# A change to a kernel

A Trainium2 kernel in raw Bass. Each change is traced through the code before it is run; then its result is given, and at the end why.

## The inputs

From the reference program:

~~~python
D_MODEL = 1024
BATCH = 1
SEQ = 256
DEPTH = 2
D_MIX = D_MODEL
CONV_W = D_MIX // 4
CONV_K = 31
POOL_W = D_MIX // 4
POOL_WINDOWS = (2, 4, 8, 16)
POOL_G = 4
POOL_GW = POOL_W // POOL_G
HEAD_DIM = 64
ATTN_W = D_MIX // 2
N_HEADS = ATTN_W // HEAD_DIM
IDX_HEADS = 4
IDX_DIM = 64
TOPK_MAX = 256
Q_BLOCK = 128
ROPE_THETA = 10000.0
PLE_DIM = 256
EPS = 1e-6
SPLITS = (CONV_W, CONV_W, CONV_W,
          POOL_W, POOL_W,
          ATTN_W, ATTN_W, ATTN_W, ATTN_W,
          IDX_HEADS * IDX_DIM, IDX_DIM, IDX_HEADS)
D_IN = 3 * CONV_W + 2 * POOL_W + 4 * ATTN_W + IDX_HEADS * IDX_DIM + IDX_DIM + IDX_HEADS
CTX_LEN = 256
GRID_W = 64
NEG_INF = -1e30
GLA_HEADS = 6
GLA_DK = 32
GLA_DV = 64
GLA_LOWRANK = 16
GLA_TAU = 16.0
GLA_CHUNK = 16
ROPE_BASE = 10000.0
SC_WIDTH = 256
SC_GROUPS = 4
NA_HEADS = 6
NA_DH = 64
NA_WIN_ROWS = 8
NA_WIN_COLS = 16
FFN_DIM = 2816
GLA_QK = GLA_HEADS * GLA_DK
GLA_V = GLA_HEADS * GLA_DV
NA_W = NA_HEADS * NA_DH
_drawn_inputs = setup_inputs
def setup_inputs(seed=0):
    out = dict(first_inputs(seed))
    for name, value in second_inputs(seed + 1).items():
        if name != "x":
            out[name + "_2"] = value
    return out
def setup_inputs(seed=0):
    import zlib
    import numpy as np
    out = dict(_drawn_inputs(seed))
    spreads = {}
    factors = {'conv_dw_b': 4.73,
     'conv_ln_b': 8.0,
     'conv_pw_b': 5.814,
     'pool_b': 6.271,
     'gla_wg2_fw_2': 2.916,
     'gla_bg_fw_2': 8.0,
     'gla_wg2_bw_2': 2.872,
     'gla_bg_bw_2': 8.0,
     'gla_norm_g_2': 6.386,
     'sc_conv_b_2': 8.0,
     'na_rpb_2': 64.0,
     'ffn_conv_b_2': 7.119,
     'norm_ffn_g_2': 2.962}
    for name, (base, spread) in spreads.items():
        noise = np.random.default_rng([zlib.crc32(name.encode()), seed]).standard_normal(out[name].shape)
        drawn = base * np.exp(spread * noise) if base else spread * noise
        out[name] = __import__('jax').numpy.asarray(drawn.astype(out[name].dtype))
    for name, factor in factors.items():
        out[name] = (out[name] * factor).astype(out[name].dtype)
    return out
~~~

## The kernel

This version passes the check below. Parts that the changes do not touch are left out, as marked.

~~~python
from contextlib import ExitStack
import numpy as np
import concourse.bass as bass
from concourse import mybir
F32 = mybir.dt.float32
F32R = mybir.dt.float32r
ALU = mybir.AluOpType
ACT = mybir.ActivationFunctionType
AX_X = mybir.AxisListType.X
P = 128
T = 256
TC = 512
TT = T // P
NTOK = TC // P
D = 1024
KS = D // P
DEPTH = 2
UNIT = 1024
EPS = 1e-6
# ... lines 20 to 36 left out
CTX_SUMS_AT = 6
# ... lines 38 to 49 left out
FT = FFN // P
# ... lines 51 to 91 left out
def stream():
    widths, native, beside = [], [], []
    def add(ws, unsplit=False):
# ... lines 95 to 135 left out
def layout(names):
    out, at = {}, 0
    for name, n in names:
# ... lines 139 to 145 stand in the diff
def build(nc, ws, prm, crep, cc, c1, c2, xt, ptin, mat1, wgp, nab, out):
    with ExitStack() as ctx:
        sems = {}
        def S(name):
            if name not in sems:
                sems[name] = ctx.enter_context(nc.semaphore(name))
            return sems[name]
        def sb(stack, name, shape, dt=F32):
            return stack.enter_context(nc.sbuf_tensor(name, shape, dt))
        X = sb(ctx, "X", [P, KS, TC])
# ... lines 156 to 160 left out
        CST = sb(ctx, "CST", [P, NCC])
        PRM = sb(ctx, "PRM", [P, NPC])
        MOD = sb(ctx, "MOD", [P, DEPTH, 48, 2])
        GM = sb(ctx, "GM", [P, KS, 2])
# ... lines 165 to 170 stand in the diff
            return CST[:, a:a + n]
# ... lines 172 to 201 left out
        MS1 = sb(st, "MS1", [P, 4, T])
# ... lines 203 to 220 left out
        GS = sb(mix, "GS", [P, 4, 24])
# ... lines 222 to 245 left out
        TB2 = sb(st, "TB2", [P, KS, TC])
# ... lines 247 to 255 left out
        bank = [ctx.enter_context(nc.psum_tensor(f"bank{i}", [P, 512], F32)) for i in range(8)]
# ... lines 257 to 310 left out
            def nth(self, name, k=1):
                self.seen[name] = self.seen.get(name, 0) + k
                return self.seen[name]
# ... lines 314 to 321 left out
        def ends_pair(it, uc=False):
# ... lines 323 to 416 left out
        def _(pe):
# ... lines 418 to 446 left out
                                           cst("sel")[:, 0:2 * tiles], start=True, stop=True)
# ... lines 448 to 527 left out
            def first_values():
# ... lines 529 to 547 left out
                units = {}
# ... lines 549 to 564 left out
            def half_sums(c, sq):
                b, last = 4 + c, sq.shape[1] - 1
                if b in held:
                    pe.wait_ge(*held[b])
                if c == 0:
# ... lines 570 to 576 stand in the diff
                                               start=(k == 0 and t == 0), stop=(k == last and t == TT - 1))
                ins.then_inc(S("ms_ready"), 1)
                read_by(b, "ms_eps")
            def half_spread(c):
                b = 4 + c
                pe.wait_ge(S("r_tok"), me.nth("r_tok"))
# ... lines 583 to 586 left out
                ins.then_inc(S("r_spread"), 1)
                if c == 1:
                    held[4] = held[5] = (S("t_ready"), me.nth("t_ready", 2 * KS))
            def last_tile_by_halves(slabs, rhs, sq, spread_at):
                units, b0 = [], me.next_tile()
# ... lines 592 to 614 left out
            def pair_by_halves():
# ... lines 616 to 621 left out
                for i, (s, c) in enumerate(HALF_ORDER):
# ... lines 623 to 626 left out
                    given = ("l_split", "x_split")[c]
# ... lines 628 to 638 left out
            def values_by_halves():
                def part(u, c, done, between=None):
                    hi, lo = units[u]
                    given = ("l_split", "x_split")[c]
# ... lines 643 to 660 left out
                units = {}
# ... lines 662 to 681 left out
            def stats_behind(m, n, sq):
                if m < KS - 1:
                    return
# ... lines 685 to 696 stand in the diff
                ins.then_inc(S("ms_ready"), 1)
                read_by(4, "ms_eps")
            def attention(items, score, p, pt_bank, out, uc=False, between=None):
# ... lines 700 to 722 left out
                                ins = nc.tensor.transpose(bank[b][:, c0 + k * P:c0 + (k + 1) * P], p[:, j % 3, e, k * P:(k + 1) * P], cst("ident"))
# ... lines 724 to 761 left out
            def spread_scales(given, done, n=TT):
                pe.wait_ge(S(given), me.nth(given))
                pe.wait_ge(*held[4])
                for t in range(n):
                    ins = nc.tensor.transpose(bank[4][:, t * P:(t + 1) * P], GR[:, 3, t:t + 1].broadcast_to([P, P]), cst("ident"))
                ins.then_inc(S(done), 1)
# ... lines 768 to 883 left out
                        ins = nc.tensor.matmul(bank[b][:, 0:T], cst("ones256"), src[:, k, :], start=(k == 0), stop=(k == 1))
# ... lines 885 to 965 left out
            for l in range(DEPTH):
# ... lines 967 to 1031 left out
                            ins = nc.tensor.transpose(bank[b][:, k * P:(k + 1) * P], KX[:, j, k * P:(k + 1) * P], cst("ident"))
# ... lines 1033 to 1119 left out
                            ins = nc.tensor.matmul(bank[4][:, 6 * i + 2 * k:6 * i + 2 * k + 2], OM[:, k, i * P:(i + 1) * P], cst("blk2"),
                                                   start=True, stop=True)
# ... lines 1122 to 1210 left out
                for m in range(KS):
# ... lines 1212 to 1219 stand in the diff
                for m in range(KS - 1 if uc else KS):
                    fm(FT, n, lambda s: (HHI[:, s, 0:n], HLO[:, s, 0:n]), "wo_freed", "hid_split" if m == 0 else None)
                if uc:
# ... lines 1223 to 1227 left out
        def _(act):
            me = Side(act, "act")
            split = 0
            def A(out, in_, func=ACT.Copy, **kw):
                return nc.scalar.activation(out, in_, func, **kw)
# ... lines 1233 to 1243 left out
            def rest(n=1):
                for _ in range(n):
                    me.u += 1
                    split_to(me.u + AHEAD)
# ... lines 1248 to 1255 left out
            def shift_hi(l, n, shift, rests=()):
                for s in range(KS):
                    if s in rests:
                        rest()
                    for c in range(n // T):
                        w = slice(c * T, (c + 1) * T)
                        act.wait_ge(S("t_ready"), me.nth("t_ready"))
                        A(NHI[:, s, w], TB2[:, s, w], ACT.Identity, bias=MOD[:, l, shift + s, c:c + 1]).then_inc(S("xh_ready"), 1)
            def copy_rows(b, tiles=1):
# ... lines 1265 to 1267 left out
                    act.wait_ge(S("cols_ready"), me.nth("cols_ready"))
# ... lines 1269 to 1282 stand in the diff
                    if i == sq_at:
                        act.wait_ge(S("wo_freed"), me.nth("wo_freed"))
                        A(sq[:, sq.shape[1] - 1, T:TC], X[:, KS - 1, T:TC], ACT.Square).then_inc(S("sq_ready"), 1)
                    if i in rests:
                        rest()
# ... lines 1288 to 1294 stand in the diff
            def residual(n, units, sq, halves=False):
                ring = sq.shape[1]
                for m in range(KS + 2):
                    if halves and m == KS + 1:
# ... lines 1299 to 1311 stand in the diff
                            act.wait_ge(S("sq_used"), 2 * summed[0] + (m - 4) // 2)
                        k = min(KS, ring) - 2 + m - KS
                        A(sq[:, k, 0:n], X[:, m - 2, 0:n], ACT.Square).then_inc(S("sq_ready"), 1)
                summed[0] += 1
                me.tile += KS
            def unscaled_hi(l, s):
                A(NHI[:, s, 0:T], X[:, s, 0:T], ACT.Identity, scale=prm_col(f"norm{l}", s)).then_inc(S("xh_ready"), 1)
            def split_hi(n, src, o, given, slabs=range(KS), first=0):
                for s in slabs:
                    act.wait_ge(S(given), me.nth(given))
# ... lines 1322 to 1351 left out
            for l in range(DEPTH):
                if l == 0:
                    for k in range(KS // 2):
# ... lines 1355 to 1357 left out
# ... lines 1358 to 1364 stand in the diff
                for s in range(KS):
                    if s in (2, 5, 7):
                        rest()
# ... lines 1368 to 1371 left out
                    if s == 0:
                        act.wait_ge(S("r_spread"), l + 1)
                        A(MS1[:, 3, :], bank[4][:, 0:T]).then_inc(S("r_copied"), 1)
                    act.wait_ge(S("t_ready"), me.nth("t_ready"))
                    A(NHI[:, s, T:TC], Y1[:, s, :]).then_inc(S("xh_ready"), 1)
                act.wait_ge(S("r_tok"), me.nth("r_tok"))
# ... lines 1378 to 1399 left out
                def beside(t):
                    if t == 2:
                        for qt in range(TT):
                            act.wait_ge(S("wi_ready"), me.nth("wi_ready"))
                            A(WI[:, qt, :], bank[6 + qt][:, 64:64 + IDXH]).then_inc(S("wi_freed"), 1)
                    if l > 0 and t == 0:
                        act.wait_ge(S("ld_ctx"), 16)
                    if l > 0 and 1 <= t <= 4:
                        A(PL[:, 2 * t - 2:2 * t, :], X[:, 2 * t - 2:2 * t, T:TC], ACT.Square).then_inc(S("csq_ready"), 1)
# ... lines 1409 to 1418 left out
                for t in range(UNDIVIDED):
# ... lines 1420 to 1422 left out
                    A(Z[:, t, :], Z[:, t, :], ACT.Identity, bias=prm_col(f"bin{l}", t)).then_inc(S("z_freed"), 1)
                    beside(t)
                for t in range(UNDIVIDED, NZ1):
# ... lines 1426 to 1430 left out
                    A(Z[:, t, :], bank[t % 4 if t < ATTEND_FROM - 1 else t % 2][:, 0:T], ACT.Identity,
                      bias=prm_col(f"bin{l}", t)).then_inc(S("z_freed"), 1)
# ... lines 1433 to 1435 left out
                    if t == ROW_GROUP_AT - 1:
# ... lines 1437 to 1443 stand in the diff
# ... lines 1444 to 1477 left out
                    if t == 23:
                        act.wait_ge(S("pv_done"), 8 * l + 8)
                        out(1)
# ... lines 1481 to 1487 stand in the diff
# ... lines 1488 to 1516 left out
                for m in range(KS + 2):
# ... lines 1518 to 1527 left out
                    if l > 0 and m < KS:
# ... lines 1529 to 1535 stand in the diff
            me.seen["z_freed"] = NZ1 * DEPTH
            for l in range(DEPTH):
                uc = l < DEPTH - 1
                n = TC if uc else T
                seqs = 2 if uc else 1
# ... lines 1541 to 1658 left out
                for k in range(3):
                    act.wait_ge(S("gpv_done"), me.nth("gpv_done"))
# ... lines 1661 to 1667 stand in the diff
                            A(NHI[:, 3 + k, 0:n], ZB[:, Z2["scx"] + k, 0:n]).then_inc(S("xh_ready"), 1)
# ... lines 1669 to 1679 left out
                softmax(items2(uc), L2, PT2, ST2, 1.0, done2, False, end_of_gated)
# ... lines 1681 to 1687 stand in the diff
                    if p < FT:
                        for w in range(2):
# ... lines 1690 to 1693 left out
                            A(CF[:, w, p % 3, 0:n], bank[me.next_tile()][:, 0:n], ACT.Identity,
                              bias=prm_col(f"fb{l}", j), scale=prm_col(f"fw{l}", 2 * FT + j)).then_inc(S("centre_ready"), 1)
# ... lines 1696 to 1701 left out
                    if p >= 2:
                        act.wait_ge(S("hid_ready"), me.nth("hid_ready"))
# ... lines 1704 to 1710 stand in the diff
            V = nc.vector
# ... lines 1712 to 1722 left out
            def rest(n=1):
                for _ in range(n):
                    me.u += 1
                    split_to(me.u + AHEAD)
# ... lines 1727 to 1743 stand in the diff
                at = min(2 * (m - 5), sq.shape[1] - 2)
                dve.wait_ge(S("sq_ready"), me.nth("sq_ready", 2 if m == KS - 2 else 1))
                if m == KS - 1:
                    dve.wait_ge(S("sq_used"), me.nth("sq_used"))
# ... lines 1748 to 1763 stand in the diff
                V.tensor_tensor(Y1[:, 0:2, :], Y1[:, 0:2, :], Y1[:, 2 * k:2 * k + 2, :], ALU.add).then_inc(S("sq_sum"), 1)
                dve.wait_ge(S("sq_sum"), me.nth("sq_sum"))
            def divide(l, t):
                dve.wait_ge(S("unit_done"), (4 + NZ1 + 2 + 2 * KS) * l + 4 + t + 1)
                V.tensor_tensor(Z[:, t, :], bank[t][:, 0:T], MS1[:, 3, :], ALU.mult).then_inc(S("zr_ready"), 1)
# ... lines 1769 to 1772 left out
            def split_lo(n, src, o, done, slabs=range(KS)):
                for s in slabs:
                    dve.wait_ge(S("xh_ready"), me.nth("xh_ready"))
                    V.tensor_tensor(NLO[:, s, o:o + n], src[:, s, 0:n], NHI[:, s, o:o + n].bitcast(F32), ALU.subtract).then_inc(S(done), 1)
# ... lines 1777 to 1833 left out
            for l in range(DEPTH):
                if l == 0:
                    dve.wait_ge(S("ld_gain"), 16)
                    for k in range(KS // 2):
# ... lines 1838 to 1840 left out
# ... lines 1841 to 1849 stand in the diff
                    if s in (2, 5, 7):
                        rest()
                    if s == 0:
                        dve.wait_ge(S("r_copied"), l + 1)
                    if s < KS:
                        V.scalar_tensor_tensor(Y1[:, s, :], X[:, s, 0:T], prm_col(f"norm{l}", s), MS1[:, 3, :],
                                               ALU.mult, ALU.mult).then_inc(S("t_ready"), 1)
# ... lines 1857 to 1897 left out
                        V.tensor_tensor(sc, sc, causal, ALU.add).then_inc(S("dve_chain"), 1)
# ... lines 1899 to 1905 left out
                        V.tensor_scalar(MB[:, qt, 0:nk], sc, -2.0e38, -1.0e30, ALU.is_gt, ALU.mult).then_inc(S("dve_chain"), 1)
                        dve.wait_ge(S("dve_chain"), me.nth("dve_chain"))
                        V.tensor_tensor(MB[:, qt, 0:nk], MB[:, qt, 0:nk], causal, ALU.add).then_inc(S("dve_chain"), 1)
# ... lines 1909 to 1951 left out
                for t in range(NZ1):
# ... lines 1953 to 1966 left out
                    if l > 0 and t == CTX_SUMS_AT - 1:
                        dve.wait_ge(S("csq_ready"), KS // 2)
# ... lines 1969 to 1979 stand in the diff
# ... lines 1980 to 2011 left out
                def lows(src, slabs, first):
                    for m in slabs:
                        dve.wait_ge(S("xh_ready"), me.nth("xh_ready"))
# ... lines 2015 to 2023 stand in the diff
# ... lines 2024 to 2031 left out
                if l > 0:
# ... lines 2033 to 2035 left out
                    V.tensor_tensor(GF[:], GM[:, :, 0], prm_col("fin1", 0, KS), ALU.mult).then_inc(S("gf_made"), 1)
# ... lines 2037 to 2053 left out
                for m in range(KS):
                    rest()
                    dve.wait_ge(S("gate_freed"), me.nth("gate_freed"))
                    V.tensor_tensor(PL[:, m, :], PL[:, m, :], SG[:, m % 2, :], ALU.mult).then_inc(S("dve_chain"), 1)
                    dve.wait_ge(S("dve_chain"), me.nth("dve_chain"))
                    V.tensor_tensor(X[:, m, 0:T], X[:, m, 0:T], PL[:, m, :], ALU.add).then_inc(S("x_new"), 1)
# ... lines 2060 to 2070 left out
                    unscaled_lo(1, KS - 1)
# ... lines 2072 to 2083 stand in the diff
            for s in range(KS + 1):
                if s == 6:
                    rest()
                if s < KS:
                    V.scalar_tensor_tensor(TB2[:, s, 0:T], X[:, s, 0:T], GF[:, s:s + 1], bank[4][:, 0:T],
                                           ALU.mult, ALU.mult).then_inc(S("t_ready"), 1)
                if s >= 1:
                    dve.wait_ge(S("xh_ready"), me.nth("xh_ready"))
                    dve.wait_ge(S("t_ready"), me.nth("t_ready"))
# ... lines 2093 to 2097 left out
            def modulate(l, n, gain, shift, scale, rests=()):
                seqs = n // T
                V.scalar_tensor_tensor(GM[:, :, 0:seqs], MOD[:, l, scale:scale + KS, 0:seqs], 1.0, bl(prm_col(gain, 0, KS), seqs),
                                       ALU.add, ALU.mult).then_inc(S("dve_chain"), 1)
                dve.wait_ge(S("dve_chain"), me.nth("dve_chain"))
# ... lines 2103 to 2109 stand in the diff
                    dve.wait_ge(S("xh_ready"), me.nth("xh_ready"))
                    dve.wait_ge(S("t_ready"), me.nth("t_ready"))
                    return V.scalar_tensor_tensor(NLO[:, s, w], TB2[:, s, w], MOD[:, l, shift + s, c:c + 1],
                                                  NHI[:, s, w].bitcast(F32), ALU.add, ALU.subtract)
                for s in range(KS + 1):
# ... lines 2115 to 2118 left out
                    if s >= 1:
                        for c in range(seqs):
# ... lines 2121 to 2126 stand in the diff
                V.scalar_tensor_tensor(X[:, KS - 1, T:TC], bank[6][:, 0:T], MOD[:, l, gate + KS - 1, 1:2], X[:, KS - 1, T:TC],
                                       ALU.mult, ALU.add).then_inc(S("wo_freed"), 1)
            tile_end = [0]
            def modulate_by_halves(l, gain, shift, scale, before, beside_hidden, residual_at, root_at, rests, split_at=None):
                V.scalar_tensor_tensor(GM[:], MOD[:, l, scale:scale + KS, :], 1.0, bl(prm_col(gain, 0, KS), 2),
                                       ALU.add, ALU.mult).then_inc(S("dve_chain"), 1)
                dve.wait_ge(S("dve_chain"), me.nth("dve_chain"))
# ... lines 2134 to 2142 stand in the diff
                                           bank[4 + c][:, 0:T], ALU.mult, ALU.mult).then_inc(S("t_ready"), 1)
                def low(i):
# ... lines 2145 to 2147 left out
                    dve.wait_ge(S("t_ready"), me.nth("t_ready"))
# ... lines 2149 to 2161 left out
                for i in range(2 * KS + 1):
# ... lines 2163 to 2172 left out
                    if i == KS - 2:
                        low(i - 1)
                        dve.wait_ge(S("r_spread"), me.nth("r_spread"))
# ... lines 2176 to 2180 left out
                    if i >= 1:
# ... lines 2182 to 2190 stand in the diff
                                               ALU.mult, ALU.add).then_inc(S("wo_lat"), 1)
                        continue
# ... lines 2193 to 2199 stand in the diff
                        w = slice(c * T, (c + 1) * T)
                        ins = V.scalar_tensor_tensor(X[:, m, w], b[:, w], MOD[:, l, gate + m, c:c + 1], X[:, m, w],
# ... lines 2202 to 2206 left out
            for l in range(DEPTH):
                uc = l < DEPTH - 1
                n = TC if uc else T
                seqs = 2 if uc else 1
                nt = 2 * seqs
# ... lines 2212 to 2227 left out
                    V.tensor_tensor(a, a, x, ALU.mult).then_inc(S("dve_chain"), 1)
                    dve.wait_ge(S("dve_chain"), me.nth("dve_chain"))
                    w = [prm_col(f"scw{l}", 2 * tap + k) for tap in range(3)]
                    V.tensor_scalar(x, a, w[1], prm_col(f"scbias{l}", k), ALU.mult, ALU.add).then_inc(S("dve_chain"), 1)
                    dve.wait_ge(S("dve_chain"), me.nth("dve_chain"))
                    a, y = seq(a, n), seq(x, n)
                    V.scalar_tensor_tensor(y[:, :, 1:], a[:, :, :-1], w[0], y[:, :, 1:], ALU.mult, ALU.add).then_inc(S("dve_chain"), 1)
                    dve.wait_ge(S("dve_chain"), me.nth("dve_chain"))
                    V.scalar_tensor_tensor(y[:, :, :-1], a[:, :, 1:], w[2], y[:, :, :-1], ALU.mult, ALU.add).then_inc(S("dve_chain"), 1)
# ... lines 2237 to 2313 left out
                def masks(i):
# ... lines 2315 to 2325 left out
                    last = across(bank[4][:], 4)
                    V.tensor_tensor(across(two, 2), last[:, :, 0:2, :], mask("maskf", 2), ALU.mult)
                    V.tensor_tensor(across(OM[:, 2, 0:T], 2), last[:, :, 2:4, :], mask("maskb", 2), ALU.mult).then_inc(S("am_read"), 1)
# ... lines 2329 to 2332 left out
                def output(k):
                    z = ZB[:, Z2["r"] + k, 0:n]
# ... lines 2335 to 2343 stand in the diff
                    V.tensor_tensor(z, z, bank[O_BANK[k]][:, 0:n], ALU.mult).then_inc(S("yo_ready"), 1)
# ... lines 2345 to 2397 left out
                for i in range(nt):
                    masks(i)
# ... lines 2400 to 2409 stand in the diff
# ... lines 2410 to 2514 left out
def constants():
    f = np.float32
    cc, c1, c2 = np.zeros((P, NCC), f), np.zeros((P, NC1), f), np.zeros((P, NC2), f)
    def put(arr, table, name, value):
        a, n = table[name]
        arr[:, a:a + n] = value
# ... lines 2521 to 2556 left out
    put(c2, C2, "maskf", i[:, None] <= i[None, :])
    put(c2, C2, "maskb", i[:, None] >= i[None, :])
    v = np.arange(T)
# ... lines 2560 to 2565 stand in the diff
    t = np.arange(T)
# ... lines 2567 to 2572 left out
def kernel(**inp):
# ... lines 2574 to 2579 left out
    def put(units):
        nonlocal at
        for u in units:
            assert u.shape[1] == WIDTHS[at]
            ws[W_AT[at], :, 0:u.shape[1]] = u
            at += 1
# ... lines 2586 to 2659 left out
    cc, c1, c2 = constants()
# ... lines 2661 to 2668 left out
~~~

## The check

Each version is built for the chip and then run in the instruction-level simulator with its race detector on. The run must end, and the outputs must be finite and agree with the reference within bounds. A version can fail by a data race, a semaphore race, a deadlock, NaN or inf, wrong values, a read of memory that it has not written, or a refusal by the build. The simulator fills memory that was never written with NaN and refuses most reads of bytes that still belong to an earlier tile.

## Change 1, to the kernel above

~~~diff
--- before.py
+++ after.py
@@ -139,7 +139,7 @@
         out[name] = (at, n)
         at += n
     return out, at
-CC, NCC = layout([("ident", P), ("ones", P), ("ones256", P), ("blk", P), ("glrone", 1), ("sel", 10), ("qsc", 1), ("blk2", 2)])
+CC, NCC = layout([("ident", P), ("ones", P), ("ones256", P), ("blk", P), ("glrone", 1), ("sel", 10), ("qsc", 1), ("blk2", 2), ("eps", 1)])
 C1, NC1 = layout([("perm", P), ("cos", T), ("sin", T), ("causal", 2 * T), ("win0", 4 * T), ("win1", 4 * P)])
 C2, NC2 = layout([("perm", P), ("cos", T), ("sin", T), ("uf", T), ("ub", T), ("maskf", P), ("maskb", P),
                   ("bd4", T), ("bd2", P)])
@@ -165,6 +165,7 @@
         CV2 = sb(ctx, "CV2", [P, KS, 40])
         ROWS = sb(ctx, "ROWS", [P, 512])
         GR = sb(ctx, "GR", [P, 4, 2 * TT])
+        UNREAD = sb(ctx, "UNREAD", [P, 1])
         PICK = sb(ctx, "PICK", [P, 2 * NTOK - 1])
         def cst(name):
             a, n = CC[name]
@@ -570,7 +571,7 @@
                     pe.wait_ge(S("sq_gathered"), me.nth("sq_gathered"))
                     me.nth("sq_ready", KS // 2)
                 pe.wait_ge(S("sq_ready"), me.nth("sq_ready"))
-                for k in (0, last):
+                for k in (0, last - 1, last):
                     for t in range(TT):
                         ins = nc.tensor.matmul(bank[b][:, 0:TT], sq[:, k, c * T + t * P:c * T + (t + 1) * P],
                                                PICK[:, NTOK - 1 - t:NTOK - 1 - t + TT],
@@ -685,12 +686,11 @@
                 if 4 in held:
                     pe.wait_ge(*held[4])
                 nt, last = n // P, sq.shape[1] - 1
-                for k in (0, last):
+                for k in (0, last - 1, last):
                     if k == 0:
                         pe.wait_ge(S("sq_gathered"), me.nth("sq_gathered"))
                     else:
-                        me.nth("sq_ready", KS // 2)
-                        pe.wait_ge(S("sq_ready"), me.nth("sq_ready"))
+                        pe.wait_ge(S("sq_ready"), me.nth("sq_ready", 1 if k == last else KS // 2))
                     for t in range(nt):
                         ins = nc.tensor.matmul(bank[4][:, 0:nt], sq[:, k, t * P:(t + 1) * P], PICK[:, NTOK - 1 - t:NTOK - 1 - t + nt],
                                                start=(k == 0 and t == 0), stop=(k == last and t == nt - 1))
@@ -1212,8 +1212,13 @@
                     if m > 0:
                         fm(KS, n, rhs, "wo_freed")
                     stats_behind(m, n, SQ2)
-                spread_scales("r_tok", "r_spread", n // P)
-                held[4] = (S("t_ready"), me.nth("t_ready", KS * seqs))
+                spread_scales("r_tok", "r_spread")
+                if uc:
+                    pe.wait_ge(*held[5])
+                    for t in range(TT):
+                        ins = nc.tensor.transpose(bank[5][:, t * P:(t + 1) * P], GR[:, 3, TT + t:TT + t + 1].broadcast_to([P, P]), cst("ident"))
+                    ins.then_inc(S("r_spread"), 1)
+                held[4] = held[5] = (S("t_ready"), me.nth("t_ready", KS * seqs))
                 fm_side_by_side(AHEAD, n, rhs, "up_freed", "x_split")
                 for m in range(AHEAD, 2 * FT):
                     fm(KS, n, rhs, "up_freed")
@@ -1269,14 +1274,16 @@
                 made_rows[0] += 1
                 A(ROWS[:], bank[b][:]).then_inc(S("rows_copied"), 1)
             made_rows = [0]
-            def guess(m, g, given):
+            def guess(m, g, given, bias=0.0):
                 act.wait_ge(S(given), me.nth(given))
-                A(g, m, ACT.Abs_reciprocal_sqrt).then_inc(S("rs_guess"), 1)
+                A(g, m, ACT.Abs_reciprocal_sqrt, bias=bias).then_inc(S("rs_guess"), 1)
+            def load_root_table():
+                A(UNREAD[:], cst("eps"), ACT.Abs_reciprocal_sqrt)
             def squares(n, sq, s, k):
                 A(sq[:, k:k + 2, 0:n], X[:, s:s + 2, 0:n], ACT.Square).then_inc(S("sq_ready"), 1)
             summed = [0]
             def shift_by_halves(l, shift, beside_hidden, sq, sq_at, root_at, rests, split_at=None):
-                guess(GR[:, 0, 0:TT], GR[:, 2, 0:TT], "ms_eps")
+                guess(bank[4][:, 0:TT], GR[:, 2, 0:TT], "ms_ready", cst("eps"))
                 if -1 in rests:
                     rest()
                 for i, (s, c) in enumerate(HALF_ORDER):
@@ -1288,7 +1295,7 @@
                     if i == split_at:
                         split_to(me.u + 1 + AHEAD)
                     if i == root_at:
-                        guess(GR[:, 0, TT:], GR[:, 2, TT:], "ms_eps")
+                        guess(bank[5][:, 0:TT], GR[:, 2, TT:], "ms_ready", cst("eps"))
                     act.wait_ge(S("t_ready"), me.nth("t_ready"))
                     A(NHI[:, s, c * T:(c + 1) * T], scaled_half(s, c, beside_hidden), ACT.Identity,
                       bias=MOD[:, l, shift + s, c:c + 1]).then_inc(S("xh_ready"), 1)
@@ -1299,13 +1306,15 @@
                         act.wait_ge(S("wo_lat"), me.nth("wo_lat"))
                         A(sq[:, ring - 1, 0:T], X[:, KS - 1, 0:T], ACT.Square).then_inc(S("sq_ready"), 1)
                         continue
-                    if m < KS:
-                        rest(1 if halves and m == KS - 1 else units)
                     if m >= 3 and m % 2 == 1 and m < KS:
                         act.wait_ge(S("wo_freed"), me.nth("wo_freed", 2))
                         if m - 3 >= ring:
                             act.wait_ge(S("sq_used"), 2 * summed[0] + (m - 5) // 2)
                         squares(n, sq, m - 3, min(m - 3, ring - 2))
+                    if m < KS:
+                        rest(1 if halves and m == KS - 1 else units)
+                    if m == KS:
+                        load_root_table()
                     if m >= KS:
                         act.wait_ge(S("wo_freed"), me.nth("wo_freed"))
                         if m == KS and m - 2 >= ring:
@@ -1358,7 +1367,9 @@
                         squares(T, Y1, 2 * k, 2 * k)
                         split_to((1, 1, 2, 2)[k])
                 rest(2 if l == 0 else 1)
-                guess(GR[:, 0, 0:TT], GR[:, 2, 0:TT], "ms_eps")
+                if l == 0:
+                    act.wait_ge(S("ld_cst"), 16)
+                guess(bank[4][:, 0:TT], GR[:, 2, 0:TT], "ms_ready", cst("eps"))
                 if l > 0:
                     rest()
                 zb = NZ1 * l
@@ -1437,7 +1448,7 @@
                         copy_rows(5, 2)
                     beside(t)
                     if l > 0 and t == CTX_SUMS_AT + 1:
-                        guess(GR[:, 0, 0:TT], GR[:, 2, 0:TT], "csum_eps")
+                        guess(bank[4][:, 0:TT], GR[:, 2, 0:TT], "csum_ready", cst("eps"))
                     if t == 3:
                         act.wait_ge(S("ki_roped"), l + 1)
                         A(Z[64:P, Z1["kiwi"], :], Z[0:64, Z1["kiwi"], :]).then_inc(S("ki_ready"), 1)
@@ -1481,7 +1492,8 @@
                         silu("cgate", 0, 2)
                 me.seen["pv_done"] = 8 * (l + 1)
                 silu("pgate", 2, 2)
-                guess(MS1[:, 0, :], MS1[:, 2, :], "cvar_eps")
+                act.wait_ge(S("cstat_ready"), me.nth("cstat_ready"))
+                guess(bank[5][:, 0:T], MS1[:, 2, :], "cstat_ready", cst("eps"))
                 def ple(u, tiles):
                     for j in tiles:
                         if j < 3:
@@ -1529,7 +1541,10 @@
                         act.wait_ge(S("tc_ready"), m + 1)
                         A(NHI[:, m, T:TC], TBC[:, m, :], ACT.Identity, bias=MOD[:, 0, SH1 + m, 1:2]).then_inc(S("xh_ready"), 1)
             rest()
+            load_root_table()
+            me.seen["ms_eps"] = DEPTH
             guess(GR[:, 0, :], GR[:, 2, :], "ms_eps")
+            me.nth("ms_ready")
             act.wait_ge(S("x_split"), me.nth("x_split", KS * DEPTH))
             act.wait_ge(S("y_split"), me.nth("y_split", KS * DEPTH))
             act.wait_ge(S("pw_freed"), 2 * DEPTH)
@@ -1661,7 +1676,7 @@
                     A(OM[:, k, 0:n], bank[O_BANK[k]][:, 0:n], ACT.Square).then_inc(S("osq_ready"), 1)
                 def end_of_gated(i):
                     if i == 0:
-                        guess(GS[:, 0, 0:12 * seqs], GS[:, 2, 0:12 * seqs], "oms_eps")
+                        guess(bank[4][:, 0:12 * seqs], GS[:, 2, 0:12 * seqs], "oms_ready", cst("eps"))
                     if i == 1:
                         act.wait_ge(S("sc_ready"), me.nth("sc_ready", 2))
                         for k in range(2):
@@ -1681,7 +1696,7 @@
                 act.wait_ge(S("y_split"), me.nth("y_split", KS))
                 me.from_bank_3()
                 residual(n, 1, SQ2)
-                guess(GR[:, 0, 0:n // P], GR[:, 2, 0:n // P], "ms_eps")
+                guess(bank[4][:, 0:n // P], GR[:, 2, 0:n // P], "ms_ready", cst("eps"))
                 shift_hi(l, n, SH2)
                 act.wait_ge(S("x_split"), me.nth("x_split", KS))
                 for p in range(FT + 2):
@@ -1704,7 +1719,7 @@
                         A(HHI[:, p - 2, 0:n], CF[:, 1, (p - 2) % 3, 0:n]).then_inc(S("hh_ready"), 1)
                 act.wait_ge(S("hid_split"), me.nth("hid_split", 3))
                 residual(n, 3, SQF, uc)
-            guess(GR[:, 0, 0:TT], GR[:, 2, 0:TT], "ms_eps")
+            guess(bank[4][:, 0:TT], GR[:, 2, 0:TT], "ms_ready", cst("eps"))
         @block.vector
         def _(dve):
             me = Side(dve, "dve")
@@ -1727,17 +1742,18 @@
             def unit(n=1):
                 rest(n)
                 dve.wait_ge(S("unit_done"), me.u)
-            def rsqrt(m, g, t, out, done="dve_chain", beside=None):
+            def rsqrt(m, eps, read, g, t, out, done="dve_chain", beside=None):
                 dve.wait_ge(S("rs_guess"), me.nth("rs_guess"))
-                for o, last in ((g, "dve_chain"), (out, done)):
-                    V.scalar_tensor_tensor(t, m, -0.5, g, ALU.mult, ALU.mult).then_inc(S("dve_chain"), 1)
-                    if beside is not None:
-                        beside(o is out)
-                    dve.wait_ge(S("dve_chain"), me.nth("dve_chain"))
-                    V.tensor_tensor(t, t, g, ALU.mult).then_inc(S("dve_chain"), 1)
-                    dve.wait_ge(S("dve_chain"), me.nth("dve_chain"))
-                    V.scalar_tensor_tensor(o, t, 1.5, g, ALU.add, ALU.mult).then_inc(S(last), 1)
-                    dve.wait_ge(S(last), me.nth(last))
+                V.scalar_tensor_tensor(t, m, eps, g, ALU.add, ALU.mult).then_inc(S(read), 1)
+                if beside is not None:
+                    beside(0)
+                dve.wait_ge(S(read), me.nth(read))
+                V.scalar_tensor_tensor(t, t, -0.5, g, ALU.mult, ALU.mult).then_inc(S("dve_chain"), 1)
+                if beside is not None:
+                    beside(1)
+                dve.wait_ge(S("dve_chain"), me.nth("dve_chain"))
+                V.scalar_tensor_tensor(out, t, 1.5, g, ALU.add, ALU.mult).then_inc(S(done), 1)
+                dve.wait_ge(S(done), me.nth(done))
             def add_squares(m, n, sq):
                 if m < KS - 2:
                     return
@@ -1748,16 +1764,11 @@
                 V.tensor_tensor(sq[:, 0:2, 0:n], sq[:, 0:2, 0:n], sq[:, at:at + 2, 0:n], ALU.add).then_inc(S("sq_used"), 1)
                 if m == KS - 1:
                     dve.wait_ge(S("sq_used"), me.nth("sq_used"))
-                    V.tensor_tensor(sq[:, 0, 0:n], sq[:, 0, 0:n], sq[:, 1, 0:n], ALU.add).then_inc(S("dve_chain"), 1)
-                    dve.wait_ge(S("dve_chain"), me.nth("dve_chain"))
-                    dve.wait_ge(S("sq_ready"), me.nth("sq_ready"))
-                    V.tensor_tensor(sq[:, 0, 0:n], sq[:, 0, 0:n], sq[:, sq.shape[1] - 2, 0:n], ALU.add).then_inc(S("sq_gathered"), 1)
-                    me.nth("sq_ready")
+                    V.tensor_tensor(sq[:, 0, 0:n], sq[:, 0, 0:n], sq[:, 1, 0:n], ALU.add).then_inc(S("sq_gathered"), 1)
+                    me.nth("sq_ready", 2)
             def stats(n):
                 nt = n // P
-                dve.wait_ge(S("ms_ready"), me.nth("ms_ready"))
-                V.tensor_scalar(GR[:, 0, 0:nt], bank[4][:, 0:nt], EPS, None, ALU.add).then_inc(S("ms_eps"), 1)
-                rsqrt(*(GR[:, i, 0:nt] for i in (0, 2, 1, 3)), "r_tok")
+                rsqrt(bank[4][:, 0:nt], EPS, "ms_eps", *(GR[:, i, 0:nt] for i in (2, 1, 3)), "r_tok")
                 dve.wait_ge(S("r_spread"), me.nth("r_spread"))
             def gather_squares(k):
                 dve.wait_ge(S("sq_ready"), me.nth("sq_ready", 2 if k == 1 else 1))
@@ -1841,9 +1852,7 @@
                         if k > 0:
                             gather_squares(k)
                 rest(2 if l == 0 else 1)
-                dve.wait_ge(S("ms_ready"), me.nth("ms_ready"))
-                V.tensor_scalar(GR[:, 0, 0:TT], bank[4][:, 0:TT], EPS, None, ALU.add).then_inc(S("ms_eps"), 1)
-                rsqrt(*(GR[:, i, 0:TT] for i in (0, 2, 1, 3)), "r_tok")
+                rsqrt(bank[4][:, 0:TT], EPS, "ms_eps", *(GR[:, i, 0:TT] for i in (2, 1, 3)), "r_tok")
                 if l > 0:
                     rest()
                 for s in range(KS + 1):
@@ -1969,11 +1978,8 @@
                         for n in (4, 2):
                             V.tensor_tensor(PL[:, 0:n, :], PL[:, 0:n, :], PL[:, n:2 * n, :], ALU.add).then_inc(S("csq_sum"), 1)
                             dve.wait_ge(S("csq_sum"), me.nth("csq_sum"))
-                    if l > 0 and t == CTX_SUMS_AT + 1:
-                        dve.wait_ge(S("csum_ready"), 1)
-                        V.tensor_scalar(GR[:, 0, 0:TT], bank[4][:, 0:TT], EPS, None, ALU.add).then_inc(S("csum_eps"), 1)
                     if l > 0 and t == CTX_SUMS_AT + 2:
-                        rsqrt(*(GR[:, i, 0:TT] for i in (0, 2, 1, 3)), "rc_tok")
+                        rsqrt(bank[4][:, 0:TT], EPS, "csum_eps", *(GR[:, i, 0:TT] for i in (2, 1, 3)), "rc_tok")
                     if t == 7:
                         dve.wait_ge(S("glu_ready"), l + 1)
                         dve.wait_ge(S("z_freed"), zb + Z1["val"] + 2)
@@ -2015,9 +2021,8 @@
                         V.tensor_tensor(NLO[:, first + m, 0:T], src[:, m, :], NHI[:, first + m, 0:T].bitcast(F32),
                                         ALU.subtract).then_inc(S("y_split"), 1)
                 split_to(me.u + 1 + AHEAD)
-                dve.wait_ge(S("cstat_ready"), me.nth("cstat_ready"))
-                V.tensor_scalar(MS1[:, 0, :], bank[5][:, 0:T], EPS, None, ALU.add).then_inc(S("cvar_eps"), 1)
-                rsqrt(MS1[:, 0, :], MS1[:, 2, :], MS1[:, 1, :], MS1[:, 3, :])
+                me.nth("cstat_ready")
+                rsqrt(bank[5][:, 0:T], EPS, "cvar_eps", MS1[:, 2, :], MS1[:, 1, :], MS1[:, 3, :])
                 V.tensor_tensor(CV[:], CV[:], bc(MS1[:, 3, :], 2), ALU.mult).then_inc(S("cn_ready"), 1)
                 rest(2)
                 lows(OB, range(4), 4)
@@ -2072,12 +2077,13 @@
                 else:
                     me.nth("sq_ready", KS // 2)
             rest()
-            dve.wait_ge(S("ms_ready"), me.nth("ms_ready"))
+            dve.wait_ge(S("ms_ready"), DEPTH + 1)
             sums = bank[4][:, 0:2 * TT].rearrange("p (t k) -> p t k", k=2)
             V.tensor_scalar(GR[:, 0, TT:], sums[:, :, 0], EPS, None, ALU.add).then_inc(S("dve_chain"), 1)
             dve.wait_ge(S("dve_chain"), me.nth("dve_chain"))
             V.scalar_tensor_tensor(GR[:, 0, 0:TT], GR[:, 0, TT:], EPS, sums[:, :, 1], ALU.mult, ALU.add).then_inc(S("ms_eps"), 1)
-            rsqrt(*(GR[:, i, :] for i in (0, 2, 1, 3)), "r_tok")
+            rsqrt(GR[:, 0, :], 0.0, "dve_chain", *(GR[:, i, :] for i in (2, 1, 3)), "r_tok")
+            me.nth("ms_eps")
             me.seen["r_spread"] = DEPTH + 1
             dve.wait_ge(S("r_spread"), DEPTH + 1)
             me.seen["t_ready"] = KS * DEPTH
@@ -2103,7 +2109,7 @@
                 stats(n)
                 def scaled(s, c):
                     w = slice(c * T, (c + 1) * T)
-                    V.scalar_tensor_tensor(TB2[:, s, w], X[:, s, w], GM[:, s, c:c + 1], bank[4][:, w],
+                    V.scalar_tensor_tensor(TB2[:, s, w], X[:, s, w], GM[:, s, c:c + 1], bank[4 + c][:, 0:T],
                                            ALU.mult, ALU.mult).then_inc(S("t_ready"), 1)
                 def low(s, c):
                     w = slice(c * T, (c + 1) * T)
@@ -2121,6 +2127,8 @@
                             ins = low(s - 1, c)
                         ins.then_inc(S("x_split"), 1)
                     if s < KS and seqs == 2:
+                        if s == 0:
+                            dve.wait_ge(S("r_spread"), me.nth("r_spread"))
                         scaled(s, 1)
             def last_residual(l, gate):
                 dve.wait_ge(S("unit_done"), tile_end[0])
@@ -2134,9 +2142,7 @@
                 me.nth("sq_ready")
                 def root(c, beside=None):
                     g = slice(TT * c, TT * (c + 1))
-                    dve.wait_ge(S("ms_ready"), me.nth("ms_ready"))
-                    V.tensor_scalar(GR[:, 0, g], bank[4 + c][:, 0:TT], EPS, None, ALU.add).then_inc(S("ms_eps"), 1)
-                    rsqrt(*(GR[:, i, g] for i in (0, 2, 1, 3)), "r_tok", beside)
+                    rsqrt(bank[4 + c][:, 0:TT], EPS, "ms_eps", *(GR[:, i, g] for i in (2, 1, 3)), "r_tok", beside)
                 def scaled(i):
                     s, c = HALF_ORDER[i]
                     V.scalar_tensor_tensor(scaled_half(s, c, beside_hidden), X[:, s, c * T:(c + 1) * T], GM[:, s, c:c + 1],
@@ -2182,9 +2188,9 @@
                         low(i - 1)
             def residual(l, n, gate, units, sq, dots=(), halves=False):
                 for m in range(KS):
+                    add_squares(m, n, sq)
                     if halves and m == KS - 1:
                         rest()
-                        add_squares(m, n, sq)
                         tile_end[0] = me.u + units - 1
                         dve.wait_ge(S("lat_made"), me.nth("lat_made"))
                         V.scalar_tensor_tensor(X[:, m, 0:T], bank[me.next_tile()][:, 0:T], MOD[:, l, gate + m, 0:1], X[:, m, 0:T],
@@ -2193,7 +2199,6 @@
                     rest(units)
                     for _ in range(dots[m] if dots else 0):
                         dot()
-                    add_squares(m, n, sq)
                     dve.wait_ge(S("unit_done"), me.u)
                     b = bank[me.next_tile()]
                     for c in range(n // T):
@@ -2335,9 +2340,6 @@
                     dve.wait_ge(S("osq_ready"), me.nth("osq_ready"))
                     V.scalar_tensor_tensor(z, bank[O_BANK[k]][:, 0:n], prm_col(f"glag{l}"), z,
                                            ALU.mult, ALU.mult).then_inc(S("og_read"), 1)
-                def output_eps():
-                    dve.wait_ge(S("oms_ready"), me.nth("oms_ready"))
-                    V.tensor_scalar(GS[:, 0, 0:6 * nt], bank[4][:, 0:6 * nt], EPS, None, ALU.add).then_inc(S("oms_eps"), 1)
                 def output_norm(k):
                     z = ZB[:, Z2["r"] + k, 0:n]
                     dve.wait_ge(S("osc_ready"), me.nth("osc_ready"))
@@ -2400,10 +2402,8 @@
                 for k in range(3):
                     output(k)
                 def end_of_gated(i):
-                    if i == 0:
-                        output_eps()
                     if i == 1:
-                        rsqrt(*(GS[:, j, 0:6 * nt] for j in (0, 2, 1, 3)), "ors_ready")
+                        rsqrt(bank[4][:, 0:6 * nt], EPS, "oms_eps", *(GS[:, j, 0:6 * nt] for j in (2, 1, 3)), "ors_ready")
                     if i == 2:
                         for k in range(3):
                             output_norm(k)
@@ -2560,6 +2560,7 @@
     put(c2, C2, "bd4", i[:, None] // GDK == v[None, :] // GDV)
     put(c2, C2, "bd2", i[:, None] // GDK % 2 == i[None, :] // GDV)
     put(cc, CC, "qsc", np.where(i < 64, GDK ** -0.5, 1.0)[:, None])
+    put(cc, CC, "eps", EPS)
     put(cc, CC, "blk2", (i[:, None] // GDV == np.arange(2)[None, :]) / float(GDV))
     return cc, c1, c2
 def bias_index():
~~~

### Trace

1. The hunks in order.
 - CC gains "eps", one column, so CST grows by 4 bytes.
 - UNREAD [P,1] is new.
 - half_sums and stats_behind multiply over slots (0, last-1, last). The sq_ready counts in stats_behind are regrouped.
 - The FFN scales go to banks 4 and 5, with a second r_spread increment when `uc`.
 - guess takes a bias and now reads PSUM: banks 4 and 5, on ms_ready, csum_ready, cstat_ready and oms_ready.
 - load_root_table is added.
 - ACT residual squares before rest.
 - DVE rsqrt does one Newton step, adds eps itself and signals `read`. The separate eps adds go, except the joint norm's.
 - add_squares no longer adds slab 6, and moves ahead of rest.
 - modulate reads bank 4+c.
 - output_eps goes.
 - cc gets EPS.

2. Constant. `put(cc, CC, "eps", EPS)` fills the column on every partition. cst returns CST[:, a:a+1], a legal [P,1] bias. ACT computes func(scale*in+bias), so the guess is 1/sqrt(m+eps). The first reader is the l=0 guess, behind `act.wait_ge(S("ld_cst"), 16)`. The load itself is in left-out lines. Every later eps read follows that wait on ACT.

3. UNREAD. Several ACT instructions write it and nothing reads it. Could two of these writes race? The Trainium skill's TensorE page gives ACT a strict FIFO queue. Between two calls ACT also waits on DVE and PE results that depend on later ACT increments. No second engine touches the bytes.

4. rsqrt arithmetic: t=(m+eps)*g; t=t*(-0.5)*g; out=(t+1.5)*g. That is one Newton step, and its error is about 1.5 times the square of the guess's relative error. A guess good to 1e-3 leaves about 1.5e-6. The Trainium skill does not give the accuracy of this function. Operands: the first instruction has in0 in PSUM and g in SBUF, so only one PSUM tensor. Waits on `read`, dve_chain and `done` separate the dependent steps.

5. Removed DVE waits on ms_ready. Does DVE still read bank 4 after PE? rsqrt opens with `dve.wait_ge(S("rs_guess"), ...)`, and ACT raises rs_guess only after its own ms_ready wait and bank read. So the order is PE, ACT, DVE, with no two engines in the bank at once. PE's next write waits for ms_eps through `read_by(4, "ms_eps")`, and ms_eps now fires on the DVE read, after both reads.

6. Overwrite of GR[:,2]. ACT used to wait for ms_eps from DVE and now waits for PE only. Can it overwrite g while DVE still reads the previous g? PE waits for r_tok in spread_scales or half_spread before it forms the next sums, and r_tok is the last read of g. rc_tok plays that part for csum. GS has ors_ready by name, though its PE wait is left out.

7. Counts in part 1. ms_ready rises once per layer and once for the joint norm: 3. ACT counts 1 and 2 in guess, then `me.nth("ms_ready")` makes 3. DVE waits for DEPTH+1 = 3 explicitly. ACT sets ms_eps seen to 2 and the joint guess waits for 3. DVE's ms_eps count is 2 from rsqrt plus one nth. The joint rsqrt uses dve_chain as `read`, one increment and one nth. GR[:,0,0:TT] is ordered through rs_guess, because ACT waited for ms_eps 3.

8. Part 2 counts. FFN at l=0 gives one ms_ready, the halves two, FFN at l=1 one, the end one; ACT has one guess for each. In the halves, ACT reads bank 5 for c=1 while DVE may read bank 4, which are different banks.

9. Squares. Per residual ACT raises sq_ready at m=3, 5, 7, 8 and 9: five. Slab 6 goes to min(KS,ring)-2 and slab 7 to the slot after it, which are last-1 and last for a ring of at most 8. PE waits for 4 at last-1 and 5 at last. DVE takes 2 (m=6), 1 (m=7), then nth 2: five. DVE sums slabs 0 to 5 into slot 0, PE adds 6 and 7: eight slabs. In the halves the first wait is for 5, which covers slab 6, and the second for 6.

10. Slot reuse with a ring of 4. The m=7 squares go to slots 2,3 after sq_used 1. Slab 6 goes to slot 2 after sq_used `(8-4)//2` = 2, which is after the second add. A later residual overwrites last-1 only after ACT's guess has waited for ms_ready, so PE's new read is finished. For c=1 the second guess does that. Whether scaled_half's destination could overlap slot last-1 before then is in left-out lines.

11. Reordered residual. Can add_squares ahead of rest deadlock? DVE at m=6 needs sq_ready 2, which is ACT's m=5 squares behind wo_freed 4, DVE's m=3 result. At m=7 it needs ACT's m=7 squares, behind wo_freed 6 (m=5 done) and at most sq_used 1 (m=6 add done). ACT has passed rests 0 to 6 by then, and so has DVE. No cycle forms.

12. FFN scales. With `uc`, PE raises r_spread twice, and DVE waits once in stats and once at s==0 before scaled(0,1). Without `uc` both sides have one, and TT = n//P = 2. Both banks are then held until 16 or 8 t_ready increments. `pe.wait_ge(*held[5])` needs an entry at l=0, before any printed half_spread has run; the cstat use of bank 5 in part 1 suggests one, but the line is left out. Earlier bank 5 readers precede r_tok. Whether the up tiles ever rotate into bank 5 is left out, though the halves already keep scales in banks 4 and 5 beside running tiles.

13. cstat. ACT now counts two per layer, a bare wait and the guess. DVE keeps its last count with `me.nth("cstat_ready")`. The number of PE increments per layer is left out; a mean pass and a variance pass make two.

14. Later signals. csum_eps now rises at t=8 instead of t=7, inside the rsqrt that makes rc_tok; a PE spread on rc_tok waited for that DVE point already. oms_eps moves from item 0 to item 1. PE would hang only if it needs bank 4 between those items on a path DVE waits for, and those lines are left out. ACT's guess at item 0 needs only oms_ready.

15. Weighing. No printed line yields a fault: counts balance, banks are handed PE to ACT to DVE, and slab 6 is counted. The riskiest new access is ACT's read of banks 4 and 5, closed by rs_guess before the DVE read and ms_eps before PE's next write. What remains lies in left-out lines, among it held[5], cstat_ready and the later oms_eps. The forecast is a pass.

Verdict before the run: it passes the check (chance of passing: 70 in 100).

### Result

The version passed the check. It also gave the right result on a Trainium2 chip.

## Why change 1 passed

A near version failed with a data race:

~~~text
PsumBankConflict: PSUM bank conflict (core 0): Activation READ(bank4) and the earlier DVE READ(bank4) both use PSUM bank 4, partitions 0-31, and nothing orders them: the earlier instruction is DVE instruction #21 and engine Activation is only synchronized with DVE instructions through #18.
Prior Instruction I-12317 : DVE TensorScalarPtr wait:S[ms_ready]>=1 out=[dt.float32@GR_set:[[16, 128], [1, 2]]] in=[dt.float32@bank4_set:[[512, 128], [1, 2]], 0.000001] op0=AluOpType.add reverse0=False op1=AluOpType.bypass reverse1=False apply_transpose=False is_tensor_scalar_addr=False is_scalar_tensor_tensor=False is_tensor_tensor_scan=False negate_second_output=False  update:S[ms_eps]++1
[cut]
~~~

From that version to this one (the hunks that bear on the fault; 3 others are left out):

~~~diff
--- before.py
+++ after.py
@@ -1742,11 +1743,11 @@
                 rest(n)
                 dve.wait_ge(S("unit_done"), me.u)
-            def rsqrt(m, g, t, out, done="dve_chain", beside=None):
+            def rsqrt(m, eps, read, g, t, out, done="dve_chain", beside=None):
                 dve.wait_ge(S("rs_guess"), me.nth("rs_guess"))
-                V.scalar_tensor_tensor(t, m, -0.5, g, ALU.mult, ALU.mult).then_inc(S("dve_chain"), 1)
+                V.scalar_tensor_tensor(t, m, eps, g, ALU.add, ALU.mult).then_inc(S(read), 1)
                 if beside is not None:
                     beside(0)
-                dve.wait_ge(S("dve_chain"), me.nth("dve_chain"))
-                V.tensor_tensor(t, t, g, ALU.mult).then_inc(S("dve_chain"), 1)
+                dve.wait_ge(S(read), me.nth(read))
+                V.scalar_tensor_tensor(t, t, -0.5, g, ALU.mult, ALU.mult).then_inc(S("dve_chain"), 1)
                 if beside is not None:
                     beside(1)
@@ -1768,7 +1769,5 @@
             def stats(n):
                 nt = n // P
-                dve.wait_ge(S("ms_ready"), me.nth("ms_ready"))
-                V.tensor_scalar(GR[:, 0, 0:nt], bank[4][:, 0:nt], EPS, None, ALU.add).then_inc(S("ms_eps"), 1)
-                rsqrt(*(GR[:, i, 0:nt] for i in (0, 2, 1, 3)), "r_tok")
+                rsqrt(bank[4][:, 0:nt], EPS, "ms_eps", *(GR[:, i, 0:nt] for i in (2, 1, 3)), "r_tok")
                 dve.wait_ge(S("r_spread"), me.nth("r_spread"))
             def gather_squares(k):
@@ -1854,7 +1853,5 @@
                             gather_squares(k)
                 rest(2 if l == 0 else 1)
-                dve.wait_ge(S("ms_ready"), me.nth("ms_ready"))
-                V.tensor_scalar(GR[:, 0, 0:TT], bank[4][:, 0:TT], EPS, None, ALU.add).then_inc(S("ms_eps"), 1)
-                rsqrt(*(GR[:, i, 0:TT] for i in (0, 2, 1, 3)), "r_tok")
+                rsqrt(bank[4][:, 0:TT], EPS, "ms_eps", *(GR[:, i, 0:TT] for i in (2, 1, 3)), "r_tok")
                 if l > 0:
                     rest()
@@ -1982,9 +1979,6 @@
                             V.tensor_tensor(PL[:, 0:n, :], PL[:, 0:n, :], PL[:, n:2 * n, :], ALU.add).then_inc(S("csq_sum"), 1)
                             dve.wait_ge(S("csq_sum"), me.nth("csq_sum"))
-                    if l > 0 and t == CTX_SUMS_AT + 1:
-                        dve.wait_ge(S("csum_ready"), 1)
-                        V.tensor_scalar(GR[:, 0, 0:TT], bank[4][:, 0:TT], EPS, None, ALU.add).then_inc(S("csum_eps"), 1)
                     if l > 0 and t == CTX_SUMS_AT + 2:
-                        rsqrt(*(GR[:, i, 0:TT] for i in (0, 2, 1, 3)), "rc_tok")
+                        rsqrt(bank[4][:, 0:TT], EPS, "csum_eps", *(GR[:, i, 0:TT] for i in (2, 1, 3)), "rc_tok")
                     if t == 7:
                         dve.wait_ge(S("glu_ready"), l + 1)
@@ -2149,7 +2143,5 @@
                 def root(c, beside=None):
                     g = slice(TT * c, TT * (c + 1))
-                    dve.wait_ge(S("ms_ready"), me.nth("ms_ready"))
-                    V.tensor_scalar(GR[:, 0, g], bank[4 + c][:, 0:TT], EPS, None, ALU.add).then_inc(S("ms_eps"), 1)
-                    rsqrt(*(GR[:, i, g] for i in (0, 2, 1, 3)), "r_tok", beside)
+                    rsqrt(bank[4 + c][:, 0:TT], EPS, "ms_eps", *(GR[:, i, g] for i in (2, 1, 3)), "r_tok", beside)
                 def scaled(i):
                     s, c = HALF_ORDER[i]
@@ -2349,7 +2341,4 @@
                     V.scalar_tensor_tensor(z, bank[O_BANK[k]][:, 0:n], prm_col(f"glag{l}"), z,
                                            ALU.mult, ALU.mult).then_inc(S("og_read"), 1)
-                def output_eps():
-                    dve.wait_ge(S("oms_ready"), me.nth("oms_ready"))
-                    V.tensor_scalar(GS[:, 0, 0:6 * nt], bank[4][:, 0:6 * nt], EPS, None, ALU.add).then_inc(S("oms_eps"), 1)
                 def output_norm(k):
                     z = ZB[:, Z2["r"] + k, 0:n]
@@ -2414,8 +2403,6 @@
                     output(k)
                 def end_of_gated(i):
-                    if i == 0:
-                        output_eps()
                     if i == 1:
-                        rsqrt(*(GS[:, j, 0:6 * nt] for j in (0, 2, 1, 3)), "ors_ready")
+                        rsqrt(bank[4][:, 0:6 * nt], EPS, "oms_eps", *(GS[:, j, 0:6 * nt] for j in (2, 1, 3)), "ors_ready")
                     if i == 2:
                         for k in range(3):
~~~

The easiest place to break is the moment the sums are ready in bank 4. ACT now reads the bank itself in `guess(bank[4][:, 0:TT], GR[:, 2, 0:TT], "ms_ready", cst("eps"))`, and DVE reads it in the first instruction of `rsqrt`.

What orders them is `dve.wait_ge(S("rs_guess"), me.nth("rs_guess"))`. ACT raises rs_guess on completing its bank read, and only then does DVE read. That DVE read raises `ms_eps`, on which PE's next write waits through `read_by(4, "ms_eps")`. The chain is PE, ACT, DVE, PE.

The near version had the same ACT guess on `ms_ready`, but DVE also waited for `ms_ready` and read bank 4 in a `V.tensor_scalar` before `rsqrt`. One increment released both readers. The message shows this: I-12317 waits for `S[ms_ready]>=1`, reads bank4, updates `ms_eps`, and ACT is synchronized with DVE only through #18, not #21. With count 1 and two columns, it is the part 1 norm at l=0. This version deletes that read and folds the eps add into `rsqrt`.

The deciding rule, in the message and in the Trainium skill's PSUM page, is that two engines may not access one bank and quadrant at once, two reads included. The page measured ScalarE-read with VectorE-read raising the error on the chip.

The trace in hindsight. The forecast was right, and step 5 decided it: "So the order is PE, ACT, DVE, with no two engines in the bank at once". That is the pair the near run reports. 

Steps 2, 6, 8, 10, 12, 13 and 14 leaned on left-out lines, among them the CST load, PE's wait on `ors_ready`, the calls of the halves, the place of `scaled_half`, the first `held[5]`, whether the up tiles rotate into bank 5, PE's `cstat_ready` increments and PE's use of bank 4 between `oms_ready` and `oms_eps`. Step 4 left the accuracy of the guess open. The pass settles these for the simulator, and the right result on the chip shows one Newton step was accurate enough there for these inputs.

To carry over. When a change lets a second engine read a PSUM bank that another engine already reads, check that the second read waits on the first reader's completion rather than on the same producer's increment, and that the producer's next write waits for the last reader.
